# Opening of the fused block: separate load and on-chip transpose of the pre-mix gain, with start-up DMA issue and first weight-split work redistributed between engines

A Trainium2 kernel in raw Bass, reviewed for correctness before it was run.

## The reference

~~~python
import math
import jax, jax.numpy as jnp
from jax import lax
import numpy as np
D_MODEL = 1024
BATCH = 1
SEQ = 512
DEPTH = 1
HEAD_DIM = 64
ATTN_WIDTH = D_MODEL // 2
ATTN_HEADS = ATTN_WIDTH // HEAD_DIM
MOBA_BLOCK = 256
MOBA_TOPK = 3
Q_CHUNK = 64
POOL_WIDTH = D_MODEL // 4
POOL_WINDOWS = (2, 4, 8, 16)
POOL_GROUPS = len(POOL_WINDOWS)
POOL_GROUP_DIM = POOL_WIDTH // POOL_GROUPS
CONV_WIDTH = D_MODEL // 4
CONV_KERNEL = 31
N_BRANCHES = 3
D_FF = -(-8 * D_MODEL // (3 * 256)) * 256
REL_BUCKETS = 32
REL_MAX_DIST = 128
EPS = 1e-6
NEG = -1e30
IN_WIDTH = 3 * ATTN_WIDTH + POOL_WIDTH + 2 * CONV_WIDTH + N_BRANCHES * D_MODEL
IN_SPLITS = [ATTN_WIDTH, 2 * ATTN_WIDTH, 3 * ATTN_WIDTH,
             3 * ATTN_WIDTH + POOL_WIDTH,
             3 * ATTN_WIDTH + POOL_WIDTH + 2 * CONV_WIDTH]
kernel_name = "hybrid_gated_moba_pool_conv_block"
def rms_norm(x, g):
    xf = x.astype(jnp.float32)
    y = xf * lax.rsqrt(jnp.mean(xf * xf, axis=-1, keepdims=True) + EPS)
    return (y * g.astype(jnp.float32)).astype(x.dtype)
def t5_bucket(rel):
    n = jnp.maximum(rel, 0)
    max_exact = REL_BUCKETS // 2
    nf = jnp.maximum(n, 1).astype(jnp.float32)
    large = max_exact + (jnp.log(nf / max_exact) / math.log(REL_MAX_DIST / max_exact)
                         * (REL_BUCKETS - max_exact)).astype(jnp.int32)
    large = jnp.minimum(large, REL_BUCKETS - 1)
    return jnp.where(n < max_exact, n, large)
def moba_attention(q, k, v, rel_bias):
    B, H, S, dh = q.shape
    n_blocks = -(-S // MOBA_BLOCK)
    s_pad = n_blocks * MOBA_BLOCK
    pad = ((0, 0), (0, 0), (0, s_pad - S), (0, 0))
    q, k, v = jnp.pad(q, pad), jnp.pad(k, pad), jnp.pad(v, pad)
    k_blocks = k.reshape(B, H, n_blocks, MOBA_BLOCK, dh)
    v_blocks = v.reshape(B, H, n_blocks, MOBA_BLOCK, dh)
    k_mean = jnp.mean(k_blocks.astype(jnp.float32), axis=3)
    n_sel = min(MOBA_TOPK, n_blocks)
    scale = HEAD_DIM ** -0.5
    table_t = rel_bias.T.astype(jnp.float32)
    b_ix = jnp.arange(B)[:, None, None, None]
    h_ix = jnp.arange(H)[None, :, None, None]
    offs = jnp.arange(MOBA_BLOCK)
    blk_ids = jnp.arange(n_blocks)
    def chunk(start):
        blk = start // MOBA_BLOCK
        qf = lax.dynamic_slice_in_dim(q, start, Q_CHUNK, axis=2).astype(jnp.float32)
        q_pos = start + jnp.arange(Q_CHUNK)
        gate = jnp.einsum('bhqd,bhnd->bhqn', qf, k_mean)
        gate = jnp.where(blk_ids < blk, gate, -jnp.inf)
        _, idx = lax.top_k(gate, n_sel)
        sel_ok = idx < blk
        k_sel = k_blocks[b_ix, h_ix, idx].astype(jnp.float32)
        v_sel = v_blocks[b_ix, h_ix, idx].astype(jnp.float32)
        k_pos_sel = idx[..., None] * MOBA_BLOCK + offs
        bias_sel = table_t[h_ix[..., None], t5_bucket(q_pos[:, None, None] - k_pos_sel)]
        logit_sel = jnp.einsum('bhqd,bhqjkd->bhqjk', qf, k_sel) * scale + bias_sel
        logit_sel = jnp.where(sel_ok[..., None], logit_sel, NEG)
        own_start = blk * MOBA_BLOCK
        k_own = lax.dynamic_slice_in_dim(k, own_start, MOBA_BLOCK, axis=2).astype(jnp.float32)
        v_own = lax.dynamic_slice_in_dim(v, own_start, MOBA_BLOCK, axis=2).astype(jnp.float32)
        rel_own = q_pos[:, None] - (own_start + offs)[None, :]
        bias_own = table_t[:, t5_bucket(rel_own)]
        logit_own = jnp.einsum('bhqd,bhkd->bhqk', qf, k_own) * scale + bias_own
        logit_own = jnp.where(rel_own >= 0, logit_own, NEG)
        logits = jnp.concatenate(
            [logit_sel.reshape(B, H, Q_CHUNK, n_sel * MOBA_BLOCK), logit_own], axis=-1)
        probs = jax.nn.softmax(logits, axis=-1)
        p_sel = probs[..., :n_sel * MOBA_BLOCK].reshape(B, H, Q_CHUNK, n_sel, MOBA_BLOCK)
        p_own = probs[..., n_sel * MOBA_BLOCK:]
        out = (jnp.einsum('bhqjk,bhqjkd->bhqd', p_sel, v_sel)
               + jnp.einsum('bhqk,bhkd->bhqd', p_own, v_own))
        return out.astype(q.dtype)
    starts = jnp.arange(0, s_pad, Q_CHUNK, dtype=jnp.int32)
    outs = lax.map(chunk, starts)
    out = outs.transpose(1, 2, 0, 3, 4).reshape(B, H, s_pad, dh)
    return out[:, :, :S]
def pool_mixer(u, w_group, scale):
    B, S, C = u.shape
    uf = u.astype(jnp.float32)
    cs = jnp.cumsum(uf, axis=1)
    t = jnp.arange(1, S + 1, dtype=jnp.float32)[:, None]
    parts = []
    for g, w in enumerate(POOL_WINDOWS):
        sl = slice(g * POOL_GROUP_DIM, (g + 1) * POOL_GROUP_DIM)
        c = cs[..., sl]
        lag = jnp.pad(c, ((0, 0), (w, 0), (0, 0)))[:, :S]
        parts.append((c - lag) / jnp.minimum(t, float(w)) - uf[..., sl])
    d = jnp.stack(parts, axis=2)
    y = jnp.einsum('bsgc,gcd->bsgd', d, w_group.astype(jnp.float32)).reshape(B, S, C)
    return (y * scale.astype(jnp.float32)).astype(u.dtype)
def conv_module(u_glu, w_dw, b_dw, ln_g, ln_b):
    a, gt = jnp.split(u_glu, 2, axis=-1)
    u = a * jax.nn.sigmoid(gt)
    y = lax.conv_general_dilated(
        u, w_dw[:, None, :].astype(u.dtype), window_strides=(1,),
        padding=[(CONV_KERNEL - 1, 0)], dimension_numbers=('NWC', 'WIO', 'NWC'),
        feature_group_count=CONV_WIDTH) + b_dw
    yf = y.astype(jnp.float32)
    mu = jnp.mean(yf, axis=-1, keepdims=True)
    var = jnp.mean(jnp.square(yf - mu), axis=-1, keepdims=True)
    yn = (yf - mu) * lax.rsqrt(var + EPS) * ln_g + ln_b
    return jax.nn.silu(yn).astype(u.dtype)
def setup_inputs(seed: int = 0) -> dict:
    key = jax.random.key(seed)
    ks = jax.random.split(key, 20)
    def nrm(k, shape, s):
        return jax.random.normal(k, shape, jnp.float32) * s
    gd = POOL_GROUP_DIM
    return {
        "x": nrm(ks[0], (BATCH, SEQ, D_MODEL), 1.0),
        "pre_mix_g": 1.0 + nrm(ks[1], (DEPTH, D_MODEL), 0.1),
        "w_in": nrm(ks[2], (DEPTH, D_MODEL, IN_WIDTH), D_MODEL ** -0.5),
        "b_gate": nrm(ks[3], (DEPTH, N_BRANCHES * D_MODEL), 0.1),
        "w_attn_o": nrm(ks[4], (DEPTH, ATTN_WIDTH, D_MODEL), ATTN_WIDTH ** -0.5),
        "rel_bias": nrm(ks[5], (REL_BUCKETS, ATTN_HEADS), 0.5),
        "w_pool_g": nrm(ks[6], (DEPTH, POOL_GROUPS, gd, gd), gd ** -0.5),
        "pool_scale": 1.0 + nrm(ks[7], (DEPTH, POOL_WIDTH), 0.1),
        "w_pool_o": nrm(ks[8], (DEPTH, POOL_WIDTH, D_MODEL), POOL_WIDTH ** -0.5),
        "w_dw": nrm(ks[9], (DEPTH, CONV_KERNEL, CONV_WIDTH), CONV_KERNEL ** -0.5),
        "b_dw": nrm(ks[10], (DEPTH, CONV_WIDTH), 0.02),
        "conv_ln_g": 1.0 + nrm(ks[11], (DEPTH, CONV_WIDTH), 0.1),
        "conv_ln_b": nrm(ks[12], (DEPTH, CONV_WIDTH), 0.02),
        "w_conv_o": nrm(ks[13], (DEPTH, CONV_WIDTH, D_MODEL), CONV_WIDTH ** -0.5),
        "w_out": nrm(ks[14], (DEPTH, D_MODEL, D_MODEL), D_MODEL ** -0.5),
        "post_mix_g": 1.0 + nrm(ks[15], (DEPTH, D_MODEL), 0.1),
        "pre_ffn_g": 1.0 + nrm(ks[16], (DEPTH, D_MODEL), 0.1),
        "w_ffn_in": nrm(ks[17], (DEPTH, D_MODEL, 2 * D_FF), D_MODEL ** -0.5),
        "w_ffn_out": nrm(ks[18], (DEPTH, D_FF, D_MODEL), D_FF ** -0.5),
        "post_ffn_g": 1.0 + nrm(ks[19], (DEPTH, D_MODEL), 0.1),
    }
def reference(x, pre_mix_g, w_in, b_gate, w_attn_o, rel_bias, w_pool_g, pool_scale,
              w_pool_o, w_dw, b_dw, conv_ln_g, conv_ln_b, w_conv_o, w_out, post_mix_g,
              pre_ffn_g, w_ffn_in, w_ffn_out, post_ffn_g):
    B, S, D = x.shape
    for l in range(DEPTH):
        h = rms_norm(x, pre_mix_g[l])
        proj = h @ w_in[l]
        q, k, v, u_pool, u_conv, g_logits = jnp.split(proj, IN_SPLITS, axis=-1)
        def heads(t):
            return t.reshape(B, S, ATTN_HEADS, HEAD_DIM).transpose(0, 2, 1, 3)
        attn = moba_attention(heads(q), heads(k), heads(v), rel_bias)
        attn = attn.transpose(0, 2, 1, 3).reshape(B, S, ATTN_WIDTH) @ w_attn_o[l]
        pool = pool_mixer(u_pool, w_pool_g[l], pool_scale[l]) @ w_pool_o[l]
        conv = conv_module(u_conv, w_dw[l], b_dw[l], conv_ln_g[l], conv_ln_b[l]) @ w_conv_o[l]
        gates = jax.nn.sigmoid(g_logits + b_gate[l]).reshape(B, S, N_BRANCHES, D)
        merged = gates[:, :, 0] * attn + gates[:, :, 1] * pool + gates[:, :, 2] * conv
        x = x + rms_norm(merged @ w_out[l], post_mix_g[l])
        h = rms_norm(x, pre_ffn_g[l])
        gt, up = jnp.split(h @ w_ffn_in[l], 2, axis=-1)
        f = (jax.nn.silu(gt) * up) @ w_ffn_out[l]
        x = x + rms_norm(f, post_ffn_g[l])
    return x
_drawn_inputs = setup_inputs
def setup_inputs(seed=0):
    import zlib
    import numpy as np
    out = dict(_drawn_inputs(seed))
    spreads = {}
    factors = {'b_dw': 2.787, 'conv_ln_b': 6.365}
    for name, (base, spread) in spreads.items():
        noise = np.random.default_rng([zlib.crc32(name.encode()), seed]).standard_normal(out[name].shape)
        drawn = base * np.exp(spread * noise) if base else spread * noise
        out[name] = __import__('jax').numpy.asarray(drawn.astype(out[name].dtype))
    for name, factor in factors.items():
        out[name] = (out[name] * factor).astype(out[name].dtype)
    return out
~~~

## The kernel before

This version passed the check below.

Parts that the change does not touch are left out, as marked.

~~~python
import math
from contextlib import ExitStack
import numpy as np
import concourse.bass as bass
from concourse import mybir
F32 = mybir.dt.float32
F32R = mybir.dt.float32r
BF16 = mybir.dt.bfloat16
ALU = mybir.AluOpType
ACT = mybir.ActivationFunctionType
P = 128
SEQ = 512
D_MODEL = 1024
DFF = 2816
TOK = SEQ // P
KT = D_MODEL // P
PAIRS = 4
HEAD = 64
ATT = 512
GATES = 3 * KT
XG_PARTS = ((0, 1), (1, 2), (2, 4), (4, 6), (6, 8))
COL_Q, COL_K, COL_V, COL_POOL = 0, ATT, 2 * ATT, 3 * ATT
COL_CONV = COL_POOL + 256
COL_GATE = COL_CONV + 512
CONV_K = 31
CONV_PAD = 32
POOL_PAD = 16
EPS = 1e-6
BIAS_LEN = 640
MASKED = -1e30
FIRST_UNITS = 6
V_UNITS = 4
PAIR_GATES = (5, 6, 6, 7)
PAIR_STEPS = 9
U_MIX = FIRST_UNITS + V_UNITS + 2 * PAIRS + sum(PAIR_GATES)
U_OUT = U_MIX + KT
U_FF = U_OUT + 8
FF_TILES = DFF // P
FF_PLAIN = 2
U_DOWN = U_FF + 2 * FF_PLAIN
FF_PAIRS = FF_TILES - FF_PLAIN
FF_HALF = FF_TILES // 2
RING = 3
TOK_HALF = SEQ // 2
K_HALF = KT // 2
GROUPS = 4
PRODUCTS = 7
PR_P1, PR_P5, PR_P6, PR_P3, PR_P7, PR_P2, PR_P4 = range(1, PRODUCTS + 1)
PAIR_BANKS = [(6, 2, 7), (3, 4, 5)]
DOWN_STEPS = 7 * FF_HALF
DOWN_UNITS = (DOWN_STEPS + 1) // 2
PH_P1, PH_P2, PH_P4, PH_P6, PH_P7, PH_P5, PH_P3 = range(7)
DOWN_BANKS = [(0, 1), (2, 3), (6, 7), (0, 1), (4, 5), (0, 1), (0, 1)]
DOWN_FIRST = (PH_P1, PH_P2, PH_P4, PH_P7)
PIECES = (FF_HALF + 1) // 2
SUM_S3, SUM_S2, SUM_S1, SUM_S4 = range(4)
COMB_CHUNKS = (FF_HALF + 1) // 2
COMB_STEPS = 8 * COMB_CHUNKS
# ... lines 59 to 76 left out
V_GATE, V_PSCALE, V_BDW, V_LNG, V_LNB, V_DW = 0, 24, 26, 28, 30, 32
V_LEN = P
C_RATIO, C_INV = 0, 32
C_LEN = 34
HEAD_ROWS = (slice(0, HEAD), slice(HEAD, P))
def pair_size(p):
    return 2 + PAIR_GATES[p]
def pair_first(p):
    return FIRST_UNITS + V_UNITS + sum(pair_size(m) for m in range(p))
def first_gate(p):
    return sum(PAIR_GATES[:p])
def unit_bank(u):
    return u if u < FIRST_UNITS else (u - V_UNITS) % RING
def in_ring(u):
    return u if u < U_OUT else u - 8
def build(nc, x, x_cols, w_in, w_branch, w_out, w_ffn_in, w_ffn_out, vecs, post_mix_g, pre_ffn_g, post_ffn_g,
          rel_bias, w_pool_g, pool_const, out):
    comb = nc.dram_tensor("comb", (4, FF_HALF * P, SEQ), F32, kind="Internal").ap()
    bias_scratch = nc.dram_tensor("bias_scratch", (2 * PAIRS, BIAS_LEN), F32, kind="Internal").ap()
    base = 16512
    def at(name, kb, shape, dtype=F32):
        return nc.alloc_sbuf_tensor_at(name, [P] + shape, dtype, offset=base + int(kb * 1024))
    raw = at("raw", 0, [RING, 1024])
    w_hi = at("w_hi", 12, [RING, 1024], F32R)
    w_lo = at("w_lo", 24, [RING, 1024], F32R)
    h_hi = at("h_hi", 36, [KT, SEQ], F32R)
    h_lo = at("h_lo", 52, [KT, SEQ], F32R)
    gate = at("gate", 68, [GATES, SEQ])
    br_hi = at("br_hi", 116, [KT, SEQ], F32R)
    br_lo = at("br_lo", 132, [KT, SEQ], F32R)
    table = at("table", 71, [32])
    bias_vec = at("bias_vec", 72, [BIAS_LEN])
    junk_x = at("junk_x", 76, [D_MODEL + 8], BF16)
    conv_gate = at("conv_gate", 96, [2, SEQ])
    u_pool = at("u_pool", 190, [2, POOL_PAD + SEQ])
    sum_a = at("sum_a", 194.25, [2, POOL_PAD + SEQ])
    sum_b = at("sum_b", 118, [2, POOL_PAD + SEQ])
    u_conv = at("u_conv", 124, [2, CONV_PAD + SEQ])
    d_pool = at("d_pool", 140, [2, SEQ])
    conv_acc = at("conv_acc", 144, [2, SEQ])
    x_tok = at("x_tok", 160, [TOK, D_MODEL + 8])
    r_cols = at("r_cols", 68, [SEQ])
    xg = at("xg", 78.25, [KT + KT * SEQ])
    x_hi_a = at("x_hi_a", 100, [6, SEQ], F32R)
    x_hi_b = at("x_hi_b", 156, [2, SEQ], F32R)
    x_lo_a = at("x_lo_a", 178, [4, SEQ], F32R)
    x_lo_b = at("x_lo_b", 128.5, [4, SEQ], F32R)
    r_all = at("r_all", 198.5, [SEQ])
    q_parts = at("q_parts", 148, [2, SEQ], F32R)
    k_hi2 = at("k_hi2", 152, [2, SEQ], F32R)
    k_lo2 = at("k_lo2", 112, [2, SEQ], F32R)
    v_store = at("v_store", 100, [PAIRS, TOK, P])
    o_sum = at("o_sum", 156, [SEQ])
    v_parts = at("v_parts", 158, [2, TOK, P], F32R)
    pT_hi = at("pT_hi", 162, [TOK, SEQ], F32R)
# ... lines 132 to 148 left out
    g3_lo = at("g3_lo", 24, [2, SEQ], F32R)
    tm_hi = at("tm_hi", 68, [4, K_HALF, TOK_HALF], F32R)
    tm_lo = at("tm_lo", 84, [4, K_HALF, TOK_HALF], F32R)
    f_even = at("f_even", 100, [FF_HALF, SEQ])
    f_odd = at("f_odd", 122, [FF_HALF, SEQ])
    t_sum = at("t_sum", 116, [4, K_HALF, TOK_HALF])
    blk_hi = at("blk_hi", 144, [5, SEQ], F32R)
    blk_lo = at("blk_lo", 154, [5, SEQ], F32R)
# ... lines 157 to 170 left out
    s4 = at("s4", 85, [FF_HALF, TOK_HALF])
    ident = at("ident", 202, [P])
    mean_w = at("mean_w", 202.5, [P], F32R)
    pool_w = at("pool_w", 203, [2, P])
# ... lines 175 to 185 left out
    with ExitStack() as ctx:
        bank = [ctx.enter_context(nc.psum_tensor(f"bank{i}", [P, SEQ], F32)) for i in range(8)]
        def sem(name):
            return ctx.enter_context(nc.semaphore(name))
        raw_full = [sem(f"raw_full{i}") for i in range(RING)]
        x_full = [sem(f"x_full{i}") for i in range(TOK)]
        x1_full = [sem("x1_full0"), sem("x1_full1")]
        gain_full, vec_full, tab_full, pool_w_full = (
            sem("gain_full"), sem("vec_full"), sem("tab_full"), sem("pool_w_full"))
        bias_stored, bias_full, out_stored = sem("bias_stored"), sem("bias_full"), sem("out_stored")
        hi_done, lo_done, unit_done = sem("hi_done"), sem("lo_done"), sem("unit_done")
        ident_done, prep_done, pads_done, pool_w_split = (
            sem("ident_done"), sem("prep_done"), sem("pads_done"), sem("pool_w_split"))
        bias_filled, bias_spread = sem("bias_filled"), sem("bias_spread")
        sq_done, pool_tick, rstd_done, xn_done = sem("sq_done"), sem("pool_tick"), sem("rstd_done"), sem("xn_done")
        xg_full = [sem(f"xg_full{i}") for i in range(len(XG_PARTS))]
        raw_half = [sem("raw_half0"), sem("raw_half1")]
        hi_half, x_hi_done, x_lo_done, xs_done = sem("hi_half"), sem("x_hi_done"), sem("x_lo_done"), sem("xs_done")
        r_scaled, r_spread, r_turned, r_ready, gate_ready = (
            sem("r_scaled"), sem("r_spread"), sem("r_turned"), sem("r_ready"), sem("gate_ready"))
        h_hi_done, h_lo_done = sem("h_hi_done"), sem("h_lo_done")
        const_full, low_rest_done, eps_put = sem("const_full"), sem("low_rest_done"), sem("eps_put")
        acc_act, acc_dve, qk_hi, k_zeroed = sem("acc_act"), sem("acc_dve"), sem("qk_hi"), sem("k_zeroed")
        s_full, s_read, exp_done, inv_done, p_ready = (
            sem("s_full"), sem("s_read"), sem("exp_done"), sem("inv_done"), sem("p_ready"))
        t_full, t_hi, t_read = sem("t_full"), sem("t_hi"), sem("t_read")
        vo_full, vo_hi, vo_read = sem("vo_full"), sem("vo_hi"), sem("vo_read")
        v_full, v_kept = sem("v_full"), sem("v_kept")
        o_moved, o_summed = sem("o_moved"), sem("o_summed")
        conv_step, ln_act, ln_dve, ln_mm, ln_rstd, d_done, br_split, br_mm, br_act, br_ready = (
# ... lines 216 to 229 left out
            sem("u4_full"), sem("y1_full"), sem("c_gained"), sem("y_gained"), sem("out_ready"))
        c22_gained = sem("c22_gained")
        comb_step = [sem("comb_step0"), sem("comb_step1")]
        f_summed, s_hi_done, s_lo_done, p_moved, c_made = (
            sem("f_summed"), sem("s_hi_done"), sem("s_lo_done"), sem("p_moved"), sem("c_made"))
        block = ctx.enter_context(nc.Block())
        x_tiles = x[0].rearrange("(t p) d -> p t d", p=P)
        w_dn_k = w_ffn_out[0].rearrange("(k p) n -> p k n", p=P)
        comb_k = [comb[i].rearrange("(k p) n -> p k n", p=P) for i in range(4)]
        def whole(tile):
            return tile
        def xs(k):
            return xg[:, KT + k * SEQ:KT + (k + 1) * SEQ]
        def x_hi(k):
            return x_hi_a[:, k, :] if k < 6 else x_hi_b[:, k - 6, :]
        def x_lo(k):
            return x_lo_a[:, k, :] if k < 4 else x_lo_b[:, k - 4, :]
        def k2(tile):
            return tile.rearrange("p (k c) -> p k c", k=2)
        def pair_unit_freed(p, j):
            if j < 0 and p == 0:
                return acc_dve, FIRST_UNITS
            if j < 0:
                return pair_unit_freed(p - 1, pair_size(p - 1) + j)
            if j < 2:
                return acc_dve, FIRST_UNITS + 2 * p + j + 1
            return acc_act, 2 + first_gate(p) + (j - 2) + 1
        @block.sync
        def _(sp):
            def load(u, slot, src, view):
                if not (isinstance(u, int) and u < RING):
                    sp.wait_ge(lo_done, u - RING + 1)
                sp.dma_start(view(raw[:, slot, :]), src).then_inc(raw_full[slot], 16)
            first = [COL_CONV + 256, COL_CONV, COL_CONV + 384, COL_CONV + 128, COL_POOL, COL_POOL + 128]
            def half_load(u, half, signal):
                cols = slice(half * SEQ, (half + 1) * SEQ)
                sp.dma_start(raw[:, u, cols], w_in[first[u] // P][:, cols]).then_inc(signal, 16)
            def xg_load(i):
                k, end = XG_PARTS[i]
                cols = slice(KT + k * SEQ if k else 0, KT + end * SEQ)
                sp.dma_start(xg[:, cols], x_cols[:, cols]).then_inc(xg_full[i], 16)
            half_load(0, 0, raw_half[0])
            xg_load(0)
            xg_load(1)
            half_load(1, 0, raw_half[1])
            xg_load(2)
            half_load(0, 1, raw_full[0])
            half_load(1, 1, raw_full[1])
            xg_load(3)
            xg_load(4)
            load(2, 2, w_in[first[2] // P], whole)
            for t in range(TOK):
                sp.dma_start(x_tok[:, t, 0:D_MODEL], x[0, t * P:(t + 1) * P, :]).then_inc(x_full[t], 16)
            for u in range(RING, FIRST_UNITS):
                if u < RING + 2:
                    sp.wait_ge(low_rest_done, u - RING + 1)
                load(u, u % RING, w_in[first[u] // P], whole)
                if u == RING + 1:
                    sp.dma_start(table[0:8, :], rel_bias).then_inc(tab_full, 16)
                    sp.dma_start(vec[:, :], vecs).then_inc(vec_full, 16)
                    sp.dma_start(const[:, :], pool_const).then_inc(const_full, 16)
                    sp.wait_ge(prep_done, 1)
# ... lines 292 to 294 left out
            for n in range(V_UNITS):
                u = FIRST_UNITS + n
                load(u, u % RING, w_in[COL_V // P + n], whole)
            def pair_loads(p):
                for j in range(pair_size(p)):
                    tile = [COL_Q, COL_K][j] // P + p if j < 2 else COL_GATE // P + first_gate(p) + (j - 2)
                    u = pair_first(p) + j
                    load(u, u % RING, w_in[tile], whole)
                    if j == 4:
                        if p:
# ... lines 305 to 318 left out
            for n in range(8):
# ... lines 320 to 322 left out
                if n == 7:
                    sp.wait_ge(m_lo, KT)
                    sp.dma_start(gain[:, :], bass.AP(post_mix_g.tensor, 0, [[0, P], [1, D_MODEL]])).then_inc(gain_full, 16)
                    sp.dma_start(gain_ffn[:, :], bass.AP(pre_ffn_g.tensor, 0, [[0, P], [1, D_MODEL]])).then_inc(gain_full, 16)
                    sp.dma_start(x1[:, 2:4, :], x_tiles[:, 2:4, :]).then_inc(x1_full[1], 16)
            def ff_load(e, slot):
# ... lines 329 to 332 left out
            def pair_load(slot, row, tile):
                sp.dma_start(raw_pair[:, row, slot, :],
                             w_ffn_in[bass.ds(tile, 1), :, :].rearrange("a p c -> p (a c)")).then_inc(pair_full[slot], 16)
            first_pair = FF_PLAIN // 2
            sp.wait_ge(lo_done, U_FF + 3)
# ... lines 338 to 348 left out
            def down_src(ph, k, count):
                ks = slice(k, k + count)
                if ph == PH_P1:
                    return w_dn_k[:, ks, 0:SEQ]
                if ph == PH_P3:
                    return w_dn_k[:, FF_HALF + k:FF_HALF + k + count, SEQ:]
                if ph == PH_P2:
                    return w_dn_k[:, FF_HALF + k:FF_HALF + k + count, 0:SEQ]
                return comb_k[{PH_P5: 0, PH_P6: 1, PH_P7: 2, PH_P4: 3}[ph]][:, ks, :]
            for n in range(DOWN_UNITS):
                u = U_DOWN + n
# ... lines 360 to 364 left out
                if n == 3:
                    sp.dma_start(gain[:, :], bass.AP(post_ffn_g.tensor, 0, [[0, P], [1, D_MODEL]])).then_inc(gain_full, 16)
                if n == 5:
                    for chain in range(2):
                        sp.wait_ge(comb_step[chain], 16 * COMB_STEPS // 2)
                for ph, k, i, count in down_loads(n):
                    sp.dma_start(k2(raw[:, u % RING, :])[:, i:i + count, :], down_src(ph, k, count))\
                      .then_inc(raw_full[u % RING], 16)
            for m, t in enumerate((2, 3, 0, 1)):
# ... lines 374 to 378 left out
        @block.gpsimd
        def _(pool):
            pool.memset(ident[:, :], 0.0).then_inc(pool_tick, 1)
            pool.wait_ge(pool_tick, 1)
            pool.affine_select(out=ident[:, :], in_=ident[:, :], compare_op=ALU.not_equal, fill=1.0, base=0,
                               pattern=[[-1, P]], channel_multiplier=1).then_inc(ident_done, 1)
            tick = 1
            pool.memset(bias_vec[0:8, 0:P - 1], 8 * MASKED).then_inc(bias_filled, 1)
            pool.memset(bias_vec[0:8, P - 1:], 8.0).then_inc(bias_filled, 1)
            pool.memset(stat[:, 88:96], -0.5).then_inc(pool_tick, 1)
            tick += 1
            pool.wait_ge(pool_tick, tick)
            for u in range(2):
                pool.wait_ge(hi_done, u + 1)
                pool.tensor_tensor(w_lo[:, u, SEQ:], raw[:, u, SEQ:], w_hi[:, u, SEQ:].bitcast(F32), ALU.subtract)\
                    .then_inc(low_rest_done, 1)
            pool.memset(u_conv[:, :, 0:CONV_PAD], 0.0).then_inc(pads_done, 1)
            pool.memset(u_pool[:, :, 0:POOL_PAD], 0.0).then_inc(pads_done, 1)
            pool.wait_ge(sq_done, TOK)
            pool.tensor_tensor(stat[:, 8:12], stat[:, 0:4], stat[:, 88:92], ALU.pow).then_inc(rstd_done, TOK)
            pool.wait_ge(bias_filled, 2)
            pool.wait_ge(tab_full, 16)
            for bucket, near, far in bias_buckets():
                span = slice(P - 1 + near, P - 1 + far)
                pool.tensor_scalar(bias_vec[0:8, span], bias_vec[0:8, span], table[0:8, bucket:bucket + 1], None, ALU.mult)\
                    .then_inc(bias_spread, 1)
            n = POOL_PAD + SEQ
            def link(ins):
# ... lines 407 to 505 left out
        def _(act):
            def hi(u, slot):
                act.wait_ge(raw_full[slot], _raw_count(u, slot))
                if not (isinstance(u, int) and u < RING):
                    act.wait_ge(unit_done, in_ring(u) - RING + 1 if isinstance(u, int) else u)
                act.activation(w_hi[:, ring_slot(u, slot), :], raw[:, slot, :], ACT.Copy).then_inc(hi_done, 1)
            def ring_slot(u, slot):
                return in_ring(u) % RING
            def hi_at(u, slot, hslot, loads, done):
                act.wait_ge(raw_full[slot], loads)
                act.wait_ge(unit_done, done)
                act.activation(w_hi[:, hslot, :], raw[:, slot, :], ACT.Copy).then_inc(hi_done, 1)
            nsq = 0
            over_model = 1.0 / math.sqrt(D_MODEL)
            def square_sum(in_, col, scrap, scale=1.0):
                nonlocal nsq
                if nsq:
                    act.wait_ge(sq_done, nsq)
                nsq += 1
                act.activation(scrap, in_, ACT.Square, scale=scale, accum_out=stat[:, col:col + 1]).then_inc(sq_done, 1)
            def half_hi(u):
                act.wait_ge(raw_half[u], 16)
                act.activation(w_hi[:, u, 0:SEQ], raw[:, u, 0:SEQ], ACT.Copy).then_inc(hi_half, 1)
            def rest_hi(u):
                act.wait_ge(raw_full[u], 16)
                act.activation(w_hi[:, u, SEQ:], raw[:, u, SEQ:], ACT.Copy).then_inc(hi_done, 1)
            def x_hi_part(i):
                act.wait_ge(xg_full[i], 16)
                for k in range(*XG_PARTS[i]):
                    act.activation(x_hi(k), xs(k), ACT.Copy, scale=xg[:, k:k + 1]).then_inc(x_hi_done, 1)
            half_hi(0)
            x_hi_part(0)
            x_hi_part(1)
            half_hi(1)
            x_hi_part(2)
            rest_hi(0)
            rest_hi(1)
            x_hi_part(3)
            x_hi_part(4)
            hi(2, 2)
            for t in range(TOK):
                act.wait_ge(x_full[t], 16)
                if t == 0:
                    act.wait_ge(eps_put, 1)
# ... lines 550 to 552 left out
            act.wait_ge(r_turned, 1)
            act.activation(r_all[:, :], bank[7][:, :], ACT.Copy).then_inc(r_ready, 1)
            for c in range(2):
                act.wait_ge(acc_dve, c + 1)
                act.activation(conv_gate[:, c, :], conv_gate[:, c, :], ACT.Tanh, scale=0.5).then_inc(acc_act, 1)
            def h_hi_part(k):
                act.wait_ge(xs_done, k + 1)
                act.activation(h_hi[:, k, :], xs(k), ACT.Copy).then_inc(h_hi_done, 1)
            hi(5, 2)
            for k in range(K_HALF):
                h_hi_part(k)
            hi(6, 0)
            for k in range(K_HALF, KT):
                h_hi_part(k)
            hi(7, 1)
# ... lines 568 to 571 left out
            for t in range(TOK):
# ... lines 573 to 576 left out
                act.activation(v_store[:, :, t, :], bank[V_BANK + t][:, :].rearrange("p (a c) -> p a c", c=P), ACT.Copy,
                               scale=stat[:, 4 + t:5 + t]).then_inc(v_kept, 1)
            act.wait_ge(v_kept, TOK)
            def exp(p, i):
# ... lines 581 to 584 left out
                act.activation(prob[:, i % 2, 0:w], neg_logit[:, i % 2, 0:w], ACT.Exp, bias=neg_max[:, i:i + 1],
                               scale=-1.0, accum_out=row_sum[:, i:i + 1]).then_inc(exp_done, 1)
            def pT_hi_part(p, i):
                qt = i % 4
# ... lines 589 to 664 left out
            def branch_steps(j):
# ... lines 666 to 674 left out
                if j == 7:
# ... lines 676 to 680 left out
                    act.wait_ge(ln_act, 6)
                    act.activation(t3[:, :, :], conv_acc[:, :, :], ACT.Tanh, scale=0.5).then_inc(ln_act, 1)
                if j == 6:
                    act.activation(t1[:, :, :], d_pool[:, :, :], ACT.Copy).then_inc(ln_act, 1)
                if j == 8:
                    for c in range(2):
                        act.wait_ge(br_mm, c + 1)
                        act.activation(br_hi[:, 4 + c, :], bank[5 + c][:, :], ACT.Copy,
                                       scale=vec[:, V_PSCALE + c:V_PSCALE + c + 1]).then_inc(br_act, 1)
                    act.wait_ge(ln_dve, 9)
                    act.activation(br_hi[:, 6:8, :], t3[:, :, :], ACT.Copy, scale=0.5).then_inc(br_act, 1)
            for p in range(PAIRS):
                pair_steps(p)
# ... lines 694 to 696 left out
            def wo_hi_part(n):
                u = U_OUT + n
                half, kp = divmod(n, 4)
                act.wait_ge(raw_full[u % RING], 16 * (u // RING + 1))
                act.activation(wo_hi[half][:, 2 * kp:2 * kp + 2, :], k2(raw[:, u % RING, :]), ACT.Copy).then_inc(hi_done, 1)
            def hi_int(u):
                hi_at(u, u % RING, in_ring(u) % RING, 16 * (u // RING + 1), in_ring(u) - RING + 1)
# ... lines 704 to 793 left out
            def down_hi(n):
# ... lines 795 to 797 left out
                used = slice(0, SEQ * len(down_steps(n)))
                act.activation(w_hi[:, down_slot(n), used], raw[:, u % RING, used], ACT.Copy).then_inc(hi_done, 1)
            def s_hi_part(n):
                for ph, k, i, count in down_loads(n):
# ... lines 802 to 902 left out
        def _(dve):
            def lo(dst, slot, src_hi, count):
                dve.wait_ge(hi_done, count)
                dve.tensor_tensor(dst, src_hi[0], src_hi[1], ALU.subtract).then_inc(lo_done, 1)
            def lo_at(slot, hslot, count):
                lo(w_lo[:, hslot, :], slot, (raw[:, slot, :], w_hi[:, hslot, :].bitcast(F32)), count)
            def lo_int(u):
                lo_at(u % RING, in_ring(u) % RING, u + 1)
            def wo_lo_part(n):
                u = U_OUT + n
                half, kp = divmod(n, 4)
                ks = slice(2 * kp, 2 * kp + 2)
                lo(wo_lo[half][:, ks, :], u % RING, (k2(raw[:, u % RING, :]), wo_hi[half][:, ks, :].bitcast(F32)), u + 1)
            dve.memset(x_tok[:, :, D_MODEL:D_MODEL + 1], math.sqrt(D_MODEL * EPS)).then_inc(eps_put, 1)
            dve.memset(pool_w[:, :, :], 0.0).then_inc(prep_done, 1)
            dve.memset(mean_w[:, :].bitcast(F32), 1.0 / 256).then_inc(prep_done, 1)
            for head in range(2):
                dve.memset(k_lo2[HEAD_ROWS[1 - head], head, :].bitcast(F32), 0.0).then_inc(k_zeroed, 1)
            def lo_first_half(u):
                dve.wait_ge(hi_half, u + 1)
                dve.tensor_tensor(w_lo[:, u, 0:SEQ], raw[:, u, 0:SEQ], w_hi[:, u, 0:SEQ].bitcast(F32), ALU.subtract)\
                   .then_inc(lo_done, 1)
            def x_lo_part(k):
                dve.wait_ge(x_hi_done, k + 1)
                dve.scalar_tensor_tensor(out=x_lo(k), in0=xs(k), scalar=xg[:, k:k + 1], in1=x_hi(k).bitcast(F32),
                                         op0=ALU.mult, op1=ALU.subtract).then_inc(x_lo_done, 1)
            lo_first_half(0)
            x_lo_part(0)
            x_lo_part(1)
            lo_first_half(1)
            for k in range(2, KT):
                x_lo_part(k)
            lo_int(2)
            dve.wait_ge(rstd_done, TOK)
            dve.tensor_scalar(stat[:, 4:8], stat[:, 8:12], math.sqrt(D_MODEL), None, ALU.mult).then_inc(r_scaled, 1)
            dve.wait_ge(r_scaled, 1)
            dve.tensor_copy(r_cols[:, :].rearrange("p (t c) -> p t c", c=P),
                            stat[:, 4:8].rearrange("p (t c) -> p t c", c=1).to_broadcast([P, TOK, P])).then_inc(r_spread, 1)
            lo_int(3)
            lo_int(4)
            def gate_scale(c):
                dve.wait_ge(unit_done, 2 * c + 1)
                dve.tensor_tensor(conv_gate[:, c, :], bank[2 * c][:, :], r_all[:, :], ALU.mult).then_inc(acc_dve, 1)
            def glu(c):
                dve.wait_ge(acc_act, c + 1)
                dve.scalar_tensor_tensor(out=conv_gate[:, c, :], in0=conv_gate[:, c, :], scalar=1.0, in1=r_all[:, :],
                                         op0=ALU.add, op1=ALU.mult).then_inc(gate_ready, 1)
                dve.wait_ge(gate_ready, c + 1)
                dve.wait_ge(unit_done, 2 * c + 2)
                dve.tensor_tensor(u_conv[:, c, CONV_PAD:], conv_gate[:, c, :], bank[2 * c + 1][:, :], ALU.mult)\
                   .then_inc(acc_dve, 1)
            def pool_scale(c):
                dve.wait_ge(unit_done, 4 + c + 1)
                dve.tensor_tensor(u_pool[:, c, POOL_PAD:], bank[4 + c][:, :], r_all[:, :], ALU.mult).then_inc(acc_dve, 1)
            def scale_x(k):
                dve.scalar_tensor_tensor(out=xs(k), in0=xs(k), scalar=xg[:, k:k + 1], in1=r_all[:, :],
                                         op0=ALU.mult, op1=ALU.mult).then_inc(xs_done, 1)
            def h_lo_part(k):
                dve.wait_ge(h_hi_done, k + 1)
                dve.tensor_tensor(h_lo[:, k, :], xs(k), h_hi[:, k, :].bitcast(F32), ALU.subtract).then_inc(h_lo_done, 1)
            dve.wait_ge(r_ready, 1)
            gate_scale(0)
            gate_scale(1)
            scale_x(0)
            scale_x(1)
            glu(0)
            lo_int(5)
            scale_x(2)
            scale_x(3)
            glu(1)
            lo_int(6)
            for k in range(K_HALF, KT):
                scale_x(k)
            pool_scale(0)
# ... lines 977 to 986 left out
            for c in range(2):
                w = c * CONV_K + CONV_K - 1
                dve.tensor_scalar(conv_acc[:, c, :], u_conv[:, c, CONV_PAD:], half_dw[:, w:w + 1],
                                  vec[:, V_BDW + c:V_BDW + c + 1], ALU.mult, ALU.add).then_inc(conv_step, 1)
            for k in range(K_HALF):
                h_lo_part(k)
            lo_int(8)
            for k in range(K_HALF, KT):
                h_lo_part(k)
            for u in range(9, FIRST_UNITS + V_UNITS + 2):
# ... lines 997 to 1060 left out
            TAPS = ({1: 0, 2: 2, 3: 4, 6: 6}, {0: 8, 1: 10, 2: 12, 6: 14, 7: 16},
# ... lines 1062 to 1336 left out
            def down_lo(n):
                u = U_DOWN + n
                dve.wait_ge(hi_done, u + 1)
                used = slice(0, SEQ * len(down_steps(n)))
                dve.tensor_tensor(w_lo[:, down_slot(n), used], raw[:, u % RING, used],
                                  w_hi[:, down_slot(n), used].bitcast(F32), ALU.subtract).then_inc(lo_done, 1)
            def s_lo_part(n):
                done = down_split_count(n - 1)
# ... lines 1345 to 1368 left out
            def token_sum(m):
                which, piece = divmod(m, PIECES)
                ks = slice(2 * piece, min(2 * piece + 2, FF_HALF))
                if which == SUM_S3:
                    dve.tensor_tensor(s3[:, ks, :], f11[:, ks, :], f21[:, ks, :], ALU.add).then_inc(f_summed, 1)
                elif which == SUM_S2:
                    dve.wait_ge(f_summed, SUM_S3 * PIECES + piece + 1)
                    dve.tensor_tensor(s2[:, ks, :], f22[:, ks, :], s3[:, ks, :], ALU.subtract).then_inc(f_summed, 1)
                elif which == SUM_S1:
                    dve.tensor_tensor(s1[:, ks, :], f21[:, ks, :], f22[:, ks, :], ALU.subtract).then_inc(f_summed, 1)
                else:
                    dve.wait_ge(f_summed, SUM_S2 * PIECES + piece + 1)
                    dve.tensor_tensor(s4[:, ks, :], s2[:, ks, :], f12[:, ks, :], ALU.add).then_inc(f_summed, 1)
            def add_product(c, ph):
                for t in range(2):
# ... lines 1384 to 1388 left out
            def add_x1(c, i, t, half):
                cols, r = slice(half * SEQ, (half + 1) * SEQ), 60 + (t + 2) % TOK
                dve.scalar_tensor_tensor(out=x1[:, t, cols], in0=c[:, i, :], scalar=stat[:, r:r + 1],
                                         in1=x1[:, t, cols], op0=ALU.mult, op1=ALU.add).then_inc(out_ready, 1)
            for n in range(2, DOWN_UNITS):
                if n == 2:
# ... lines 1395 to 1435 left out
        def _(pe):
            def mm3(dst, a_hi, a_lo, b_hi, b_lo, start, stop, resumed=False):
                pe.matmul(dst, a_hi, b_hi, start=start, stop=False, skip_group_check=resumed)
                pe.matmul(dst, a_hi, b_lo, start=False, stop=False, skip_group_check=resumed)
                return pe.matmul(dst, a_lo, b_hi, start=False, stop=stop, skip_group_check=resumed)
            def unit(slot, dst, m_hi_, m_lo_, before_k=None, cols=slice(0, SEQ)):
                for k in range(KT):
                    if before_k:
                        before_k(k)
                    ins = mm3(dst[:, cols], w_hi[:, slot, k * P:(k + 1) * P], w_lo[:, slot, k * P:(k + 1) * P],
                              m_hi_[:, k, cols], m_lo_[:, k, cols], k == 0, k == KT - 1)
                return ins
            pe.wait_ge(ident_done, 1)
            for _ in range(15):
                pe.transpose(bank[7][:, 0:P], ident[:, :], ident[:, :])
            def first_product(u, k):
                ws = slice(k * P, (k + 1) * P)
                return mm3(bank[u][:, :], w_hi[:, u, ws], w_lo[:, u, ws], x_hi(k), x_lo(k), k == 0, k == KT - 1)
            def very_first():
                pe.wait_ge(hi_half, 1)
                pe.wait_ge(x_hi_done, 1)
                pe.matmul(bank[0][:, :], w_hi[:, 0, 0:P], x_hi(0), start=True, stop=False)
                pe.wait_ge(lo_done, 1)
                pe.matmul(bank[0][:, :], w_lo[:, 0, 0:P], x_hi(0), start=False, stop=False)
                pe.wait_ge(x_lo_done, 1)
                pe.matmul(bank[0][:, :], w_hi[:, 0, 0:P], x_lo(0), start=False, stop=False)
            for part in range(0, KT, 2):
                for u in range(2):
                    if part == 0 and u == 1:
                        pe.wait_ge(lo_done, 2)
                    if part == K_HALF:
                        pe.wait_ge(low_rest_done, u + 1)
                    for k in (part, part + 1):
                        if u == 0:
# ... lines 1470 to 1476 left out
            for u in range(2, FIRST_UNITS):
                pe.wait_ge(lo_done, u + 1)
                for k in range(KT):
                    ws = slice(k * P, (k + 1) * P)
                    ins = mm3(bank[u][:, :], w_hi[:, u % RING, ws], w_lo[:, u % RING, ws], x_hi(k), x_lo(k), k == 0,
                              k == KT - 1)
                ins.then_inc(unit_done, 1)
                if u == 2:
                    pe.wait_ge(r_spread, 1)
                    for t in range(TOK):
                        ts = slice(t * P, (t + 1) * P)
                        ins = pe.transpose(bank[7][:, ts], r_cols[:, ts], ident[:, :])
                    ins.then_inc(r_turned, 1)
            def scores(p, i):
# ... lines 1491 to 1612 left out
            for m in range(KT):
# ... lines 1614 to 1629 left out
                ins.then_inc(unit_done, 1)
            def out_tile(half, t, ks):
                dst = bank[(D0, D1)[half][t]]
                for k in ks:
# ... lines 1634 to 1680 left out
            def product(block, lhs, b, first):
# ... lines 1682 to 1685 left out
                ins.then_inc(prod_done, 1)
            def tokens(ks, cols):
                return h_hi[:, ks, cols], h_lo[:, ks, cols]
            def mixed(i):
# ... lines 1690 to 1765 left out
MIX_BANK = [3, 0]
V_BANK = 3
D0, D1 = [6, 7, 0, 1], [2, 3, 4, 5]
FFB = [6, 2, 7, 3]
# ... lines 1770 to 1781 left out
def kernel(**inputs):
    import numpy as _np
    import concourse.bacc as _bacc
    from concourse import mybir as _mybir
    from concourse.bass_utils import run_bass_kernel_spmd as _run
    a = {k: _np.asarray(v) for k, v in inputs.items()}
    def columns(v):
        return v.reshape(-1, P).T
    vecs = _np.concatenate(
        [columns(a["b_gate"][0]), columns(a["pool_scale"][0]), columns(a["b_dw"][0]),
         columns(a["conv_ln_g"][0]), columns(a["conv_ln_b"][0]), a["w_dw"][0].T[:P], a["w_dw"][0].T[P:],
         _np.zeros((P, V_LEN - 32 - 2 * CONV_K), _np.float32)], axis=1)
    x_cols = _np.concatenate([columns(a["pre_mix_g"][0]),
                              a["x"][0].T.reshape(KT, P, SEQ).transpose(1, 0, 2).reshape(P, KT * SEQ)], axis=1)
    w_branch = _np.concatenate([a["w_attn_o"][0], a["w_pool_o"][0], a["w_conv_o"][0]], axis=0)
    def units(w):
        return w.reshape(KT, P, -1, P).transpose(2, 1, 0, 3).reshape(-1, P, KT * P)
    w_in = units(a["w_in"][0])
    w_v = a["w_in"][0][:, COL_V:COL_POOL].reshape(V_UNITS, 2, P, ATT).transpose(0, 2, 1, 3).reshape(V_UNITS, P, KT * P)
    w_in[COL_V // P:COL_POOL // P] = w_v
    w_out = a["w_out"][0].reshape(TOK, 2, P, 2, SEQ).transpose(3, 0, 2, 1, 4).reshape(2, TOK, P, 2 * SEQ)
    feeds = [("x", a["x"]), ("x_cols", x_cols), ("w_in", w_in), ("w_branch", units(w_branch)), ("w_out", w_out),
             ("w_ffn_in", units(a["w_ffn_in"][0])), ("w_ffn_out", a["w_ffn_out"]), ("vecs", vecs),
             ("post_mix_g", a["post_mix_g"]), ("pre_ffn_g", a["pre_ffn_g"]), ("post_ffn_g", a["post_ffn_g"]),
             ("rel_bias", a["rel_bias"].T), ("w_pool_g", a["w_pool_g"]),
             ("pool_const", pooling_constants())]
    nc = _bacc.Bacc("TRN2", target_bir_lowering=False, num_devices=1)
    arrays, args = {}, []
    for name, value in feeds:
        value = _np.ascontiguousarray(value)
        arrays[f"in_{name}_dram"] = value
        args.append(nc.dram_tensor(f"in_{name}_dram", value.shape, _mybir.dt.from_np(value.dtype),
                                   kind="ExternalInput").ap())
    args.append(nc.dram_tensor("out_0_dram", (1, SEQ, D_MODEL), F32, kind="ExternalOutput").ap())
    build(nc, *args)
    r = _run(nc, [arrays], core_ids=[0])
    return r.results[0]["out_0_dram"]
~~~

## The change

The start-up path is shortened so that the first projection products can begin earlier. The pre-mix gain is no longer packed ahead of the transposed input. It arrives as eight contiguous rows on the ScalarE DMA queue, TensorE transposes it between its warm-up transposes, and VectorE copies it into `g_cols` for use as per-partition scalars. ScalarE also issues the first input tile's load, and the low parts of the second halves of the first two weight units move from GpSimd to VectorE.

~~~diff
--- before.py
+++ after.py
@@ -88,9 +88,9 @@
 def unit_bank(u):
     return u if u < FIRST_UNITS else (u - V_UNITS) % RING
 def in_ring(u):
     return u if u < U_OUT else u - 8
-def build(nc, x, x_cols, w_in, w_branch, w_out, w_ffn_in, w_ffn_out, vecs, post_mix_g, pre_ffn_g, post_ffn_g,
+def build(nc, x, x_cols, pre_mix_g, w_in, w_branch, w_out, w_ffn_in, w_ffn_out, vecs, post_mix_g, pre_ffn_g, post_ffn_g,
           rel_bias, w_pool_g, pool_const, out):
     comb = nc.dram_tensor("comb", (4, FF_HALF * P, SEQ), F32, kind="Internal").ap()
     bias_scratch = nc.dram_tensor("bias_scratch", (2 * PAIRS, BIAS_LEN), F32, kind="Internal").ap()
     base = 16512
@@ -115,9 +115,11 @@
     d_pool = at("d_pool", 140, [2, SEQ])
     conv_acc = at("conv_acc", 144, [2, SEQ])
     x_tok = at("x_tok", 160, [TOK, D_MODEL + 8])
     r_cols = at("r_cols", 68, [SEQ])
-    xg = at("xg", 78.25, [KT + KT * SEQ])
+    xg = at("xg", 78.25, [KT, SEQ])
+    g_rows = at("g_rows", 70.25, [P])
+    g_cols = at("g_cols", 70.75, [KT])
     x_hi_a = at("x_hi_a", 100, [6, SEQ], F32R)
     x_hi_b = at("x_hi_b", 156, [2, SEQ], F32R)
     x_lo_a = at("x_lo_a", 178, [4, SEQ], F32R)
     x_lo_b = at("x_lo_b", 128.5, [4, SEQ], F32R)
@@ -199,8 +201,9 @@
         bias_filled, bias_spread = sem("bias_filled"), sem("bias_spread")
         sq_done, pool_tick, rstd_done, xn_done = sem("sq_done"), sem("pool_tick"), sem("rstd_done"), sem("xn_done")
         xg_full = [sem(f"xg_full{i}") for i in range(len(XG_PARTS))]
         raw_half = [sem("raw_half0"), sem("raw_half1")]
+        g_full, g_turned, g_ready = sem("g_full"), sem("g_turned"), sem("g_ready")
         hi_half, x_hi_done, x_lo_done, xs_done = sem("hi_half"), sem("x_hi_done"), sem("x_lo_done"), sem("xs_done")
         r_scaled, r_spread, r_turned, r_ready, gate_ready = (
             sem("r_scaled"), sem("r_spread"), sem("r_turned"), sem("r_ready"), sem("gate_ready"))
         h_hi_done, h_lo_done = sem("h_hi_done"), sem("h_lo_done")
@@ -238,9 +241,9 @@
         comb_k = [comb[i].rearrange("(k p) n -> p k n", p=P) for i in range(4)]
         def whole(tile):
             return tile
         def xs(k):
-            return xg[:, KT + k * SEQ:KT + (k + 1) * SEQ]
+            return xg[:, k, :]
         def x_hi(k):
             return x_hi_a[:, k, :] if k < 6 else x_hi_b[:, k - 6, :]
         def x_lo(k):
             return x_lo_a[:, k, :] if k < 4 else x_lo_b[:, k - 4, :]
@@ -264,13 +267,11 @@
             def half_load(u, half, signal):
                 cols = slice(half * SEQ, (half + 1) * SEQ)
                 sp.dma_start(raw[:, u, cols], w_in[first[u] // P][:, cols]).then_inc(signal, 16)
             def xg_load(i):
-                k, end = XG_PARTS[i]
-                cols = slice(KT + k * SEQ if k else 0, KT + end * SEQ)
-                sp.dma_start(xg[:, cols], x_cols[:, cols]).then_inc(xg_full[i], 16)
+                ks = slice(*XG_PARTS[i])
+                sp.dma_start(xg[:, ks, :], x_cols[:, ks, :]).then_inc(xg_full[i], 16)
             half_load(0, 0, raw_half[0])
-            xg_load(0)
             xg_load(1)
             half_load(1, 0, raw_half[1])
             xg_load(2)
             half_load(0, 1, raw_full[0])
@@ -387,12 +388,8 @@
             pool.memset(bias_vec[0:8, P - 1:], 8.0).then_inc(bias_filled, 1)
             pool.memset(stat[:, 88:96], -0.5).then_inc(pool_tick, 1)
             tick += 1
             pool.wait_ge(pool_tick, tick)
-            for u in range(2):
-                pool.wait_ge(hi_done, u + 1)
-                pool.tensor_tensor(w_lo[:, u, SEQ:], raw[:, u, SEQ:], w_hi[:, u, SEQ:].bitcast(F32), ALU.subtract)\
-                    .then_inc(low_rest_done, 1)
             pool.memset(u_conv[:, :, 0:CONV_PAD], 0.0).then_inc(pads_done, 1)
             pool.memset(u_pool[:, :, 0:POOL_PAD], 0.0).then_inc(pads_done, 1)
             pool.wait_ge(sq_done, TOK)
             pool.tensor_tensor(stat[:, 8:12], stat[:, 0:4], stat[:, 88:92], ALU.pow).then_inc(rstd_done, TOK)
@@ -531,10 +528,13 @@
                 act.activation(w_hi[:, u, SEQ:], raw[:, u, SEQ:], ACT.Copy).then_inc(hi_done, 1)
             def x_hi_part(i):
                 act.wait_ge(xg_full[i], 16)
                 for k in range(*XG_PARTS[i]):
-                    act.activation(x_hi(k), xs(k), ACT.Copy, scale=xg[:, k:k + 1]).then_inc(x_hi_done, 1)
+                    act.activation(x_hi(k), xs(k), ACT.Copy, scale=g_cols[:, k:k + 1]).then_inc(x_hi_done, 1)
+            act.dma_start(g_rows[0:KT, :], pre_mix_g).then_inc(g_full, 16)
+            act.dma_start(xg[:, 0:1, :], x_cols[:, 0:1, :]).then_inc(xg_full[0], 16)
             half_hi(0)
+            act.wait_ge(g_ready, 1)
             x_hi_part(0)
             x_hi_part(1)
             half_hi(1)
             x_hi_part(2)
@@ -923,15 +923,26 @@
                 dve.tensor_tensor(w_lo[:, u, 0:SEQ], raw[:, u, 0:SEQ], w_hi[:, u, 0:SEQ].bitcast(F32), ALU.subtract)\
                    .then_inc(lo_done, 1)
             def x_lo_part(k):
                 dve.wait_ge(x_hi_done, k + 1)
-                dve.scalar_tensor_tensor(out=x_lo(k), in0=xs(k), scalar=xg[:, k:k + 1], in1=x_hi(k).bitcast(F32),
+                dve.scalar_tensor_tensor(out=x_lo(k), in0=xs(k), scalar=g_cols[:, k:k + 1], in1=x_hi(k).bitcast(F32),
                                          op0=ALU.mult, op1=ALU.subtract).then_inc(x_lo_done, 1)
+            def lo_rest(u):
+                dve.wait_ge(hi_done, u + 1)
+                dve.tensor_tensor(w_lo[:, u, SEQ:], raw[:, u, SEQ:], w_hi[:, u, SEQ:].bitcast(F32), ALU.subtract)\
+                   .then_inc(low_rest_done, 1)
+            dve.wait_ge(g_turned, 1)
+            dve.tensor_copy(g_cols[:, :], bank[6][:, 0:KT]).then_inc(g_ready, 1)
+            dve.wait_ge(g_ready, 1)
             lo_first_half(0)
             x_lo_part(0)
             x_lo_part(1)
             lo_first_half(1)
-            for k in range(2, KT):
+            x_lo_part(2)
+            x_lo_part(3)
+            lo_rest(0)
+            lo_rest(1)
+            for k in range(K_HALF, KT):
                 x_lo_part(k)
             lo_int(2)
             dve.wait_ge(rstd_done, TOK)
             dve.tensor_scalar(stat[:, 4:8], stat[:, 8:12], math.sqrt(D_MODEL), None, ALU.mult).then_inc(r_scaled, 1)
@@ -954,9 +965,9 @@
             def pool_scale(c):
                 dve.wait_ge(unit_done, 4 + c + 1)
                 dve.tensor_tensor(u_pool[:, c, POOL_PAD:], bank[4 + c][:, :], r_all[:, :], ALU.mult).then_inc(acc_dve, 1)
             def scale_x(k):
-                dve.scalar_tensor_tensor(out=xs(k), in0=xs(k), scalar=xg[:, k:k + 1], in1=r_all[:, :],
+                dve.scalar_tensor_tensor(out=xs(k), in0=xs(k), scalar=g_cols[:, k:k + 1], in1=r_all[:, :],
                                          op0=ALU.mult, op1=ALU.mult).then_inc(xs_done, 1)
             def h_lo_part(k):
                 dve.wait_ge(h_hi_done, k + 1)
                 dve.tensor_tensor(h_lo[:, k, :], xs(k), h_hi[:, k, :].bitcast(F32), ALU.subtract).then_inc(h_lo_done, 1)
@@ -1445,9 +1456,13 @@
                     ins = mm3(dst[:, cols], w_hi[:, slot, k * P:(k + 1) * P], w_lo[:, slot, k * P:(k + 1) * P],
                               m_hi_[:, k, cols], m_lo_[:, k, cols], k == 0, k == KT - 1)
                 return ins
             pe.wait_ge(ident_done, 1)
-            for _ in range(15):
+            for _ in range(8):
+                pe.transpose(bank[7][:, 0:P], ident[:, :], ident[:, :])
+            pe.wait_ge(g_full, 16)
+            pe.transpose(bank[6][:, 0:KT], g_rows[0:KT, :], ident[0:KT, 0:KT]).then_inc(g_turned, 1)
+            for _ in range(9):
                 pe.transpose(bank[7][:, 0:P], ident[:, :], ident[:, :])
             def first_product(u, k):
                 ws = slice(k * P, (k + 1) * P)
                 return mm3(bank[u][:, :], w_hi[:, u, ws], w_lo[:, u, ws], x_hi(k), x_lo(k), k == 0, k == KT - 1)
@@ -1790,18 +1805,18 @@
     vecs = _np.concatenate(
         [columns(a["b_gate"][0]), columns(a["pool_scale"][0]), columns(a["b_dw"][0]),
          columns(a["conv_ln_g"][0]), columns(a["conv_ln_b"][0]), a["w_dw"][0].T[:P], a["w_dw"][0].T[P:],
          _np.zeros((P, V_LEN - 32 - 2 * CONV_K), _np.float32)], axis=1)
-    x_cols = _np.concatenate([columns(a["pre_mix_g"][0]),
-                              a["x"][0].T.reshape(KT, P, SEQ).transpose(1, 0, 2).reshape(P, KT * SEQ)], axis=1)
+    x_cols = a["x"][0].T.reshape(KT, P, SEQ).transpose(1, 0, 2)
     w_branch = _np.concatenate([a["w_attn_o"][0], a["w_pool_o"][0], a["w_conv_o"][0]], axis=0)
     def units(w):
         return w.reshape(KT, P, -1, P).transpose(2, 1, 0, 3).reshape(-1, P, KT * P)
     w_in = units(a["w_in"][0])
     w_v = a["w_in"][0][:, COL_V:COL_POOL].reshape(V_UNITS, 2, P, ATT).transpose(0, 2, 1, 3).reshape(V_UNITS, P, KT * P)
     w_in[COL_V // P:COL_POOL // P] = w_v
     w_out = a["w_out"][0].reshape(TOK, 2, P, 2, SEQ).transpose(3, 0, 2, 1, 4).reshape(2, TOK, P, 2 * SEQ)
-    feeds = [("x", a["x"]), ("x_cols", x_cols), ("w_in", w_in), ("w_branch", units(w_branch)), ("w_out", w_out),
+    feeds = [("x", a["x"]), ("x_cols", x_cols), ("pre_mix_g", a["pre_mix_g"].reshape(KT, P)),
+             ("w_in", w_in), ("w_branch", units(w_branch)), ("w_out", w_out),
              ("w_ffn_in", units(a["w_ffn_in"][0])), ("w_ffn_out", a["w_ffn_out"]), ("vecs", vecs),
              ("post_mix_g", a["post_mix_g"]), ("pre_ffn_g", a["pre_ffn_g"]), ("post_ffn_g", a["post_ffn_g"]),
              ("rel_bias", a["rel_bias"].T), ("w_pool_g", a["w_pool_g"]),
              ("pool_const", pooling_constants())]
~~~

## The check

The check is the build for the chip, then a run in the instruction-level simulator with its race detector on. The run must end, and the outputs must be finite and agree with the reference within bounds. The ways it can end:

A. it passes
B. a data race: two accesses to the same memory (SBUF, PSUM or DRAM) that nothing orders, a PSUM bank conflict among them
C. a semaphore race: a wait that different increments can meet, or an increment or clear that is not ordered with a wait and can change what the wait sees
D. deadlock or hang: instructions wait on each other for ever, whether the build finds the cycle, the simulator stops, or the run times out
E. NaN or inf turns up in an output or on the way
F. wrong values: finite, but they differ from the reference by more than the check allows
G. a read of memory that was never written or still holds another tile's data, or an access out of bounds
H. the build refuses the kernel: no space, an operand or instruction that the hardware rules do not allow, or a check of the builder such as low-precision accumulation
I. the chip stops the program with an error

## The review, before the run

**Gain path, the newest chain.** ScalarE issues `act.dma_start(g_rows[0:KT, :], pre_mix_g).then_inc(g_full, 16)`. TensorE waits `g_full` at 16, transposes into `bank[6][:, 0:KT]` and raises `g_turned`. VectorE waits `g_turned`, copies to `g_cols` and raises `g_ready`.

- The readers are ordered. ScalarE waits `g_ready` before `x_hi_part(0)`. VectorE waits its own `g_ready` before `x_lo_part` and `scale_x`.
- Each of the three semaphores has one producer and one increment event.
- There is no cycle. The DMA is ScalarE's first instruction, TensorE otherwise needs only `ident_done` from GpSimd, and VectorE has only memsets ahead of its wait.

**Transpose shape and layout.** The input is [8, 128] and the identity is `ident[0:KT, 0:KT]`, so `in.T @ identity` is [128, 8], matching `bank[6][:, 0:KT]`. All three are float32. Only the eight loaded partitions of `g_rows` are read. Element (p, k) is g[128k + p], exactly what `columns(...)` gave before.

**Bank 6.** The first six units use banks 0 to 5, and warm-up and `r_cols` use bank 7. Bank 6 is next written in the V phase (`bank[V_BANK + t]`, 3 to 6). TensorE has by then waited on `lo_done`, raised by VectorE after the `g_cols` copy completed. The warm-ups that run during the copy write bank 7, so they share no bank with the read.

**SBUF placement.** `r_cols` is 68 to 70 KB, `g_rows` 70.25 to 70.75, `g_cols` 70.75 to 70.78, `table` 71 to 71.125. `xg` is now 78.25 to 94.25, clear of `junk_x` (ends 78.02) and `conv_gate` (96). `gate` covers 68 to 116, so gate tile 1 overwrites both new tiles. ScalarE writes that tile only after its h splits waited on `xs_done` for every k, which follows the last `g_cols` read. `g_rows` was consumed before `g_ready`.

**Input tiles.** The DRAM tensor is (128, 8, 512) and both sides of each DMA use the same [128, n, 512] slice. `XG_PARTS[0]` is (0, 1), so ScalarE's `xg[:, 0:1, :]` load replaces `xg_load(0)` and keeps `xg_full[0]`. The five semaphores still get 16 each. `xs(k)` is [128, 512] as before. The new argument has the same position in `build` and `feeds`.

**`low_rest_done`, moved engine.** There are still two increments, now from VectorE.
- `lo_rest(u)` waits `hi_done` at u + 1. The first two `hi_done` increments are `rest_hi(0)` and `rest_hi(1)`.
- Sync reloads slots 0 and 1 after `low_rest_done` 1 and 2 plus `lo_done` 1 and 2, so both raw halves have been read.
- TensorE waits `low_rest_done` at `part == K_HALF`. The low columns for k 4 to 7 are the second half, so that is the right point.
- `w_hi` reuse still goes through `unit_done`, which follows TensorE's wait.

**Order across engines.** ScalarE runs x_hi 0 to 3 with `half_hi(1)` among them, then both `rest_hi`, then x_hi 4 to 7. VectorE runs x_lo 0 to 3, both `lo_rest`, then x_lo 4 to 7. The orders agree, and neither waits on a later TensorE product there. The Sync loads up to unit 2 have no waits, so none can close a loop.

**GpSimd after the removal.** The pad memsets now run earlier, into `u_conv` (124 to 128.25) and `u_pool` (190 to 194.125). Early neighbours `x_lo_b` (from 128.5) and `x_lo_a` (178 to 186) do not touch them. The pow and bias work keep their `sq_done`, `bias_filled` and `tab_full` waits.

**Numerics.** The high/low arithmetic is unchanged. The subtraction is the one VectorE already does for the first halves.

**Least trust.** The 70.25 to 70.78 KB span: some allocations are not shown, and one live at start-up there would collide. The visible start-up tiles leave the gap free, and anything later has to coexist with `gate`. The [8, 128] transpose form is the second, smaller doubt.

Chances: A 0.91, B 0.03, C 0.01, D 0.01, E 0.005, F 0.01, G 0.01, H 0.01, I 0.005.

Forecast: A

## The result

The version passed the check. It also gave the right result on a Trainium2 chip.

## Which parts matter

Each of these was run through the same check:

- the change without its part at lines 268 to 394 (from `k, end = XG_PARTS[i]`) of the kernel before: was refused by the build ("IndexError: slice (Some(0), Some(520), None) for dimension 1 is out of range [0, 8] for [128, 8, 512] /   line 1837, in kernel: build(nc, *args) /   line 260, in build: @block.sync")

## Why

The change rests on four hand-offs, and the lines above close each one.

**The gain chain.** ScalarE's first instruction is `act.dma_start(g_rows[0:KT, :], pre_mix_g).then_inc(g_full, 16)`. TensorE waits with `pe.wait_ge(g_full, 16)` before it transposes, VectorE waits for `g_turned` before its copy, and ScalarE waits for `g_ready` before `x_hi_part(0)`. Each semaphore has one producer, and none of the four steps depends on a later one.

The identity is cut to `ident[0:KT, 0:KT]`, so the eight loaded rows become 128 partitions by eight columns. Column k at partition p is gain 128k + p, which is what `columns(a["pre_mix_g"][0])` delivered before. Taking the transpose over all 128 rows of `g_rows` would have read 120 rows that nothing wrote (not run).

**The scalar operand on VectorE.** The Trainium skill's "VectorE: DVE Perf Modes" says that a per-partition scalar written by one VectorE instruction can be read stale by the next when no semaphore stands between them. Here `dve.wait_ge(g_ready, 1)` follows the copy. The order is also carried a second way: `x_lo_part` waits for `x_hi_done`, which ScalarE raises only after its own `g_ready` wait. By that reading the VectorE wait is not the only guard (not run without it).

**The moved second halves.** `low_rest_done` must still mean that `w_lo[:, u, SEQ:]` is written. `lo_rest(0)` and `lo_rest(1)` wait for `hi_done` 1 and 2, which `rest_hi(0)` and `rest_hi(1)` raise. TensorE waits `pe.wait_ge(low_rest_done, u + 1)` at `part == K_HALF`, before it uses columns from 512 on. Sync waits for the same counts before it reloads raw slots 0 and 1.

VectorE places both calls after `x_lo_part(3)`. ScalarE reaches both `rest_hi` calls after producing x_hi 0 to 3, so no wait there needs later work. Had the GpSimd loop stayed beside the new one, two engines would have written the same halves. The count would have reached 4, so an increment from either engine could have met a wait (not run).

**The first input tile.** Its load moved to ScalarE, and `xg_load(0)` left the Sync queue. `xg_full[0]` therefore still gets one increment of 16. With both loads kept, increments of two DMAs could have mixed to meet the wait for 16. The skill's "DMA: Bandwidth & Descriptors" warns against two in-flight DMAs on one semaphore for that reason (not run).

**Memory.** `g_rows` ends at 70.75 KB, where `g_cols` starts, and `table` starts at 71. Gate tile 1 spans 70 to 72 KB. ScalarE's h splits wait for `xs_done` at every k up to 8, so the last `scale_x` read of `g_cols` precedes ScalarE's gate writes. Bank 6 is outside the first six units' banks 0 to 5 and the warm-up's bank 7.

**What the partial run decides.** Without the part at lines 268 to 394, the old `xg_load` slices columns 0 to 520 of a tensor that is now [128, 8, 512], and the build refuses it. The new slicing is therefore needed by the new shape. That build stops before anything is simulated. It says nothing of what a leftover GpSimd loop or a second load of tile 0 would have done, although both removals lie in that part.

The pass does not tell which guards are needed and which are spare. The allocations that are left out above cannot be checked by reading; the pass found no collision with them.

## On a chip

A simulator pass alone leaves open how DMA completions and engine timing fall on silicon, where, by the skill's "PSUM — Partial Sum Buffer", two engines in one bank and quadrant at once raise an error and can corrupt data. The result states that this version was also right on a Trainium2 chip, so correctness is settled for that run. Nothing shown says whether the start-up became faster.

## The review in hindsight

The forecast was right. The deciding work was treating the moved second halves as a counting question: "There are still two increments, now from VectorE." The review then matched each increment to its `hi_done` source, to TensorE's wait at `K_HALF` and to the raw reloads. Comparing the order of ScalarE's and VectorE's steps closed the deadlock case, the natural worry when work joins a queue that already has waits.

The address arithmetic mattered as much. The review noticed that `gate` covers the two new tiles and found the ordering in the `xs_done` waits, instead of stopping at the absence of a start-up overlap. Its remaining doubt about the 70.25 to 70.78 KB span was fair, since some allocations are left out.

It checked the new [128, n, 512] slices against the new DRAM shape. The run without lines 268 to 394 confirms that this pairing is required: the old slice of 520 columns is refused.

One small gap: the review says VectorE waits its own `g_ready`, but does not say that `x_hi_done` already implies that order for `x_lo_part`. This did not affect the forecast.

## What to carry to other kernels

When a packed buffer is split and its tensor gains a dimension, every slice of it must be checked again; here the build refused an old two-dimensional slice because its range lay outside the new dimension. When work moves from one engine to another, count the increments of its semaphore again and check that the old producer is gone. A VectorE result used as a per-partition scalar by a later VectorE instruction needs a semaphore path, directly or through another engine, or an explicit drain between the two.
